# A change to a kernel

A Trainium2 kernel in raw Bass. Each change is traced through the code before it is run; then its result is given, and at the end why.

## The inputs

From the reference program:

~~~python
D_MODEL = 1024
BATCH = 1
SEQ = 512
DEPTH = 1
HEAD_DIM = 64
ATT_WIDTH = D_MODEL // 2
RWKV_WIDTH = D_MODEL - ATT_WIDTH
ATT_HEADS = ATT_WIDTH // HEAD_DIM
RWKV_HEADS = RWKV_WIDTH // HEAD_DIM
MIX_WIDTH = ATT_WIDTH + RWKV_WIDTH
DILATED_PATTERNS = ((128, 1), (512, 4), (2048, 16))
DECAY_LORA = 64
AAA_LORA = 64
GATE_LORA = 128
SHIFT_WIDTH = 3 * RWKV_WIDTH + DECAY_LORA + AAA_LORA + GATE_LORA
IN_WIDTH = 3 * ATT_WIDTH + SHIFT_WIDTH
PEER_N_KEYS = 128
PEER_N_EXPERTS = PEER_N_KEYS * PEER_N_KEYS
PEER_HEADS = 8
PEER_KEY_DIM = 256
PEER_TOPK = 16
PEER_TOKEN_BLOCK = 128
NORM_EPS = 1e-6
LNX_EPS = 64e-5
MASK_VALUE = -1e30
RET_W = 3 * D_MODEL // 8
RET_HEADS = RET_W // HEAD_DIM
HGRN_W = 3 * D_MODEL // 8
HGRN_HEADS = HGRN_W // HEAD_DIM
HGRN_DK = HEAD_DIM
GLA_W = D_MODEL // 4
GLA_HEADS = GLA_W // HEAD_DIM
GLA_DK = HEAD_DIM // 2
GLA_QK = GLA_HEADS * GLA_DK
GLA_GATE_RANK = 16
GLA_TAU = 16.0
D_MIX = RET_W + HGRN_W + GLA_W
CHUNK = 64
ROPE_BASE = 10000.0
def setup_inputs(seed=0):
    out = dict(first_inputs(seed))
    for name, value in second_inputs(seed + 1).items():
        if name != "x":
            out[name + "_2"] = value
    return out
def setup_inputs(seed=0):
    import zlib
    import numpy as np
    out = dict(_drawn_inputs(seed))
    spreads = {}
    factors = {'norm1_g': 4.017,
     'q_norm_g': 8.0,
     'k_norm_g': 8.0,
     'w_decay_up': 6.894,
     'k_k': 3.93,
     'k_a': 3.237,
     'lnx_g': 8.0,
     'lnx_b': 8.0,
     'norm2_g': 8.0,
     'peer_w_query': 3.061,
     'peer_sub_keys1': 3.006,
     'peer_sub_keys2': 3.229,
     'peer_u': 3.38,
     'peer_v': 3.004,
     'norm_mix_2': 5.812,
     'norm_ffn_2': 6.405,
     'ret_norm_2': 8.0,
     'hgrn_norm_2': 8.0,
     'gla_ba_2': 8.0,
     'gla_norm_2': 8.0,
     'router_group_b_2': 8.0,
     'router_expert_b_2': 34.868,
     'norm_final_2': 8.861}
    for name, (base, spread) in spreads.items():
        noise = np.random.default_rng([zlib.crc32(name.encode()), seed]).standard_normal(out[name].shape)
        drawn = base * np.exp(spread * noise) if base else spread * noise
        out[name] = jnp.asarray(drawn.astype(out[name].dtype))
    for name, factor in factors.items():
        out[name] = (out[name] * factor).astype(out[name].dtype)
    return out
~~~

## The kernel

This version passes the check below. Parts that the changes do not touch are left out, as marked.

~~~python
from contextlib import ExitStack
import math
import numpy as np
import concourse.bass as bass
from concourse import mybir
ALU = mybir.AluOpType
ACT = mybir.ActivationFunctionType
AX = mybir.AxisListType
F32 = mybir.dt.float32
F32R = mybir.dt.float32r
I32 = mybir.dt.int32
U32 = mybir.dt.uint32
P = 128
S = 512
TT = S // P
D = 1024
KD = D // P
HD = 64
# ... lines 19 to 25 left out
MOE_RING = 2
# ... lines 27 to 41 left out
RC = 64
# ... lines 43 to 93 left out
class Core:
    def __init__(self, nc, dram, ctx):
        self.nc, self.dram, self.ctx = nc, dram, ctx
        self.names = {}
        self.bank = [ctx.enter_context(nc.psum_tensor(f"bank{i}", [P, S], F32)) for i in range(8)]
    def sb(self, name, shape, dt=F32, ctx=None, side=None):
        n = self.names[name] = self.names.get(name, 0) + 1
        name = name if n == 1 else f"{name}_{n}"
        return (ctx or self.ctx).enter_context(self.nc.sbuf_tensor(name, shape, dt, side=side))
    def sems(self, ctx, *names):
        found = [ctx.enter_context(self.nc.semaphore(n)) for n in names]
        self.clear(found)
        return found if len(found) > 1 else found[0]
    def clear(self, sems):
        with self.nc.Block() as block:
            @block.sync
            def _(sp):
                for s in sems:
                    sp.sem_clear(s)
# ... lines 113 to 127 left out
RING = 3
class WeightRing:
    def __init__(self, core, items):
        self.core, self.items, self.issued = core, items, 0
        self.memory = ExitStack()
        self.slots = core.sb("weight_slots", [P, RING, KD * S], ctx=self.memory, side="right")
        self.loaded = [core.ctx.enter_context(core.nc.semaphore(f"weight_loaded{i}")) for i in range(RING)]
# ... lines 135 to 150 left out
            def _(sp):
                for i in range(max(0, self.issued - RING), self.issued):
                    self.arrived(sp, i)
# ... lines 154 to 160 left out
    core.x = core.sb("x", [P, KD, S])
    core.vec = core.sb("vec", [P, NVEC])
    core.ident = core.sb("ident", [P, P])
    core.ones = core.sb("ones", [P, P])
    core.headones = core.sb("headones", [P, P])
    core.cond = core.sb("cond", [P, 2 * KD])
    core.mod = core.sb("mod", [P, 12 * KD])
    core.gain = core.sb("gain", [P, 4 * KD])
    core.dispatched = nc.dram_tensor("dispatched", (MOE_TILES * MOE_T, D), F32, kind="Internal").ap()
    core.answered = nc.dram_tensor("answered", (MOE_TILES * MOE_T, D), F32, kind="Internal").ap()
# ... lines 171 to 176 left out
            def _(sp):
                sp.dma_start(core.vec[:, :], core.dram["vec"]).then_inc(in_loaded, 16)
                m.load(sp, m.SLOTS)
            @block.scalar
            def _(act):
                act.dma_start(core.ident[:, :], core.dram["ident"]).then_inc(in_loaded, 16)
                act.dma_start(core.ones[:, :], core.dram["ones"]).then_inc(in_loaded, 16)
                act.dma_start(core.headones[:, :], core.dram["headones"]).then_inc(in_loaded, 16)
                act.wait_ge(in_loaded, 64)
                act.activation(core.cond[:, :], core.vec[:, 0:2 * KD], ACT.Silu)
class Modulation:
    SLOTS, SUMS, BANK = 3, 3, 5
    ITEMS, NEEDED = 24, 4
    def __init__(self, core, st):
        self.core, self.issued = core, 0
        self.w = core.sb("mod_w", [P, self.SLOTS, KD, S], ctx=st)
        self.acc = core.sb("mod_acc", [P, self.SUMS, 2, S], ctx=st)
        self.weighed, self.acc_ready, self.summed, self.added = core.sems(st, "mod_weighed", "mod_acc_ready", "mod_summed", "mod_added")
        self.loaded = [core.ctx.enter_context(core.nc.semaphore(f"mod_loaded{i}")) for i in range(self.SLOTS)]
# ... lines 196 to 224 left out
    def finish(self, dve, lo, hi, norms):
        core = self.core
# ... lines 227 to 232 left out
        for j in norms:
            scale = 48 * (j // 2) + 24 * (j % 2) + 8
# ... lines 235 to 242 left out
        def _(sp):
            m.load(sp, m.NEEDED)
            sp.dma_start(core.x[:, :, :], core.dram["xT"].rearrange("(k p) t -> p k t", p=P)).then_inc(x_loaded, 16)
            core.ring.load(sp, 1)
            m.load(sp, m.NEEDED + m.SLOTS)
            core.ring.load(sp, RING)
            sp.wait_ge(x_loaded, 16)
        @block.tensor
        def _(pe):
            for n in range(m.NEEDED):
                m.on_tensor(pe, n)
        @block.vector
        def _(dve):
            for n in range(m.NEEDED):
                m.on_vector(dve, n)
            m.finish(dve, 0, m.NEEDED, [0])
def stage_norm(core, out, gain, shift):
    nc, x, total = core.nc, core.x, core.bank[0]
    with ExitStack() as st:
        rms = core.sb("rms", [P, S], ctx=st)
        squared, summed, rooted, scaled, shifted = core.sems(
# ... lines 264 to 266 left out
            def _(act):
                for k in range(KD):
                    act.activation(out[:, k, :], x[:, k, :], ACT.Square).then_inc(squared, 1)
                act.wait_ge(summed, 1)
                act.activation(rms[:, :], total[:, :], ACT.Sqrt, scale=1.0 / D, bias=1e-6).then_inc(rooted, 1)
                if shift is not None:
                    for k in range(KD):
                        act.wait_ge(scaled, k + 2)
                        act.activation(out[:, k, :], out[:, k, :], ACT.Identity, bias=shift[:, k:k + 1]).then_inc(shifted, 1)
            @block.tensor
            def _(pe):
                for k in range(KD):
                    pe.wait_ge(squared, k + 1)
                    mm = pe.matmul(total[:, :], core.ones[:, :], out[:, k, :], start=k == 0, stop=k == KD - 1)
                mm.then_inc(summed, 1)
            @block.vector
            def _(dve):
                dve.wait_ge(rooted, 1)
                dve.reciprocal(rms[:, :], rms[:, :]).then_inc(scaled, 1)
                dve.wait_ge(scaled, 1)
                for k in range(KD):
                    dve.scalar_tensor_tensor(out=out[:, k, :], in0=x[:, k, :], scalar=gain[:, k:k + 1], in1=rms[:, :],
                                             op0=ALU.mult, op1=ALU.mult).then_inc(scaled, 1)
# ... lines 290 to 298 left out
def stage_project_first(core, first, plan, rhs, m):
    nc, ring = core.nc, core.ring
    units = [(i, kind) + tile for i, (kind, tiles) in enumerate(tiles_of(core, first, plan)) for tile in tiles]
    NB, LAG = 5, 2
    with ExitStack() as st:
        bank_full, emptied = core.sems(st, "bank_full", "act_emptied")
        with nc.Block() as block:
            @block.sync
            def _(sp):
                ring.load(sp, first + len(plan) + RING)
# ... lines 309 to 330 left out
            def _(act):
                for u, (_, kind, f, rows, width, evac) in enumerate(units):
                    act.wait_ge(bank_full, u + 1)
                    evac(act, core.bank[u % NB][0:rows, 0:width], f).then_inc(emptied, 1)
                    m.load(act, m.NEEDED + u + 1 + m.SLOTS)
            @block.vector
            def _(dve):
                for u in range(len(units)):
                    m.on_vector(dve, m.NEEDED + u)
def stage_project(core, first, plan, rhs, only_dve=False):
# ... lines 341 to 366 left out
            def _(sp):
                ring.load(sp, first + len(plan) + RING)
# ... lines 369 to 381 left out
            def _(dve):
                def lower(i, k):
                    c, w = i * KD + k, ring.view(first + i)
                    dve.wait_ge(w_upper, c + 1)
                    dve.tensor_tensor(w_lo[:, c % CH, 0:w.shape[2]], w[:, k, :], w_hi[:, c % CH, 0:w.shape[2]].bitcast(F32),
                                      ALU.subtract).then_inc(w_split, 1)
                by_chunk(dve, lower, lambda f: not on_act(f), dve_emptied)
            @block.gpsimd
            def _(pool):
                for k in range(KD):
                    pool.wait_ge(r_upper, k + 1)
                    pool.tensor_tensor(r_lo[:, k, :], rhs[:, k, :], r_hi[:, k, :].bitcast(F32), ALU.subtract).then_inc(r_split, 1)
# ... lines 394 to 423 left out
def stage_attention(core, qk, v, att):
    nc = core.nc
    with ExitStack() as st:
# ... lines 427 to 442 left out
        sems = core.sems(st, *names)
# ... lines 444 to 447 left out
            def _(sp):
                sp.dma_start(dist[:, :, :], core.dram["dist"]).then_inc(tables, 16)
                sp.dma_start(count[:, :, :], core.dram["count"]).then_inc(tables, 16)
                sp.dma_start(slopes[:, :], core.dram["slopes"]).then_inc(tables, 16)
                rows = core.dispatched.rearrange("(n p) d -> p n d", p=P)
                for n in range(0, rows.shape[1], KD // 2):
                    m = min(KD // 2, rows.shape[1] - n)
                    sp.dma_start(rows[:, n:n + m, :], core.x[:, 0:2 * m, :].rearrange("p k t -> p (k t)").rearrange("p (n d) -> p n d", d=D)).then_inc(slots_filled, 16)
                sp.wait_ge(tables, 48)
        n_fills = -(-(core.dispatched.shape[0] // P) // (KD // 2))
        UNITS = [(h, i) for h in range(2) for i in range(TT)]
        with nc.Fori(0, 4) as pair:
            core.clear(sems)
            with nc.Block() as block:
                @block.gpsimd
                def _(pool):
                    pool.tensor_copy(kn[:, :], flat(qk[:, bass.ds(pair + 4, 1), :])).then_inc(k_staged, 1)
                    pool.tensor_copy(vs[:, :, :], v[:, :, bass.ds(pair * P, P)]).then_inc(v_staged, 1)
                @block.scalar
                def _(act):
# ... lines 468 to 472 left out
                    for h in range(2):
                        act.activation(qn[:, h, :], flat(qk[:, bass.ds(pair, 1), :]), ACT.Copy,
                                       scale=core.headones[:, HD * h:HD * h + 1]).then_inc(q_staged, 1)
# ... lines 476 to 553 left out
            def _(sp):
                sp.wait_ge(slots_filled, 16 * n_fills)
def inputs_to_dram(inputs):
    a = {k: np.asarray(v) for k, v in inputs.items()}
    cols = []
# ... lines 559 to 564 left out
    dram = {"vec": np.concatenate(cols, 1), "xT": a["x"][0].T, "positions": a["positions_2"]}
    for name, src in (("ada_w", "ada_w"), ("ada_w2", "w_ada_2"), ("w_in", "w_in"), ("w_in2", "w_in_2"), ("w_out", "w_out"),
                      ("w_out2", "w_out_2"), ("w_query", "peer_w_query"), ("g_up", "g_up"), ("wa2", "gla_wa2_2")):
        dram[name] = rows(src)
# ... lines 569 to 581 left out
def build(nc, dram, out):
    with ExitStack() as ctx:
        core = Core(nc, dram, ctx)
# ... lines 585 to 587 left out
        core.ring = WeightRing(core, cuts(dram["w_in"], IN1) + cuts(dram["w_out"], [512] * 2)
                               + cuts(dram["w_query"], [512] * 4) + cuts(dram["w_in2"], IN2)
                               + cuts(dram["w_out2"], [512] * 2))
        allocate(core)
        mixed = core.sb("mixed", [P, KD, S])
# ... lines 593 to 595 left out
def first_block(core, first, mixed):
    with ExitStack() as st:
        zr = core.sb("zr", [P, 14, S], ctx=st)
        with ExitStack() as s2:
# ... lines 600 to 602 left out
            with ExitStack() as s3:
# ... lines 604 to 607 left out
                stage_project_first(core, first, [("T", [copy_to(lambda f: qk[:, f, :])] * 4), ("T", [copy_to(lambda f: qk[:, 4 + f, :])] * 4),
                                                  ("N", copy_to(lambda t: v[:, t, :]))], h, m)
                stage_shifted(core, first + 3, h, zr, qk, m)
            stage_attention(core, qk, v, mixed)
        stage_rwkv(core, zr, mixed)
    stage_residual(core, first + 7, mixed, core.mod[:, 16:24])
    stage_peer(core, first + 9, mixed)
def stage_shifted(core, first, h, zr, qk, m):
    nc, ring = core.nc, core.ring
    N = 14
    with ExitStack() as st:
        stay = core.sb("stay", [P, N], ctx=st)
        gains = core.sb("qk_gains", [P, 2], ctx=st)
        sq = core.sb("qk_sq", [P, 2, S], ctx=st)
        stay_ready, gains_ready, bank_full, stayed, left, emptied = core.sems(
            st, "stay_ready", "gains_ready", "bank_full", "stayed", "left", "emptied")
        squared, summed, rooted, inverted, normed = core.sems(st, "squared", "summed", "rooted", "inverted", "normed")
        NQ = 8
        NB = 5
        item = lambda u: m.ITEMS - N + u
        done = m.NEEDED + 12
        with nc.Block() as block:
            @block.sync
            def _(sp):
                ring.load(sp, first + 4)
            @block.tensor
            def _(pe):
                for u in range(N):
                    ring.arrived(pe, first + u // 4)
                    if u >= NB:
                        pe.wait_ge(emptied, u - NB + 1)
                    w = ring.view(first + u // 4)
                    for k in range(KD):
                        mm = pe.matmul(core.bank[u % NB][:, :], w[:, k, (u % 4) * P:(u % 4) * P + P], h[:, k, :],
                                       start=k == 0, stop=k == KD - 1)
                    mm.then_inc(bank_full, 1)
                    if u % 4 == 3 or u == N - 1:
                        pe.wait_ge(bank_full, u + 1)
                        pe.sem_inc(ring.used, 1)
                    if u < NQ:
                        pe.wait_ge(squared, u + 1)
                        if u >= 2:
                            pe.wait_ge(rooted, u - 1)
                        pe.matmul(core.bank[6 + u % 2][:, :], core.headones[:, :], sq[:, u % 2, :], start=True, stop=True).then_inc(summed, 1)
# ... lines 652 to 655 left out
            def _(act):
                def square(j):
                    if j >= 2:
                        act.wait_ge(normed, j - 1)
                    act.activation(sq[:, j % 2, :], qk[:, j, :], ACT.Square).then_inc(squared, 1)
                def root(j):
                    act.wait_ge(summed, j + 1)
                    act.activation(sq[:, j % 2, :], core.bank[6 + j % 2][:, :], ACT.Sqrt, scale=1.0 / HD, bias=1e-6).then_inc(rooted, 1)
# ... lines 664 to 666 left out
                for u in range(N):
# ... lines 668 to 671 left out
                    act.wait_ge(bank_full, u + 1)
                    act.activation(zr[:, u, :], core.bank[u % NB][:, :], ACT.Copy, scale=stay[:, u:u + 1]).then_inc(stayed, 1)
# ... lines 674 to 676 left out
            def _(dve):
# ... lines 678 to 680 left out
                dve.tensor_scalar(gains[:, 0:1], core.col("q_norm_g"), HD ** -0.5, None, ALU.mult).then_inc(gains_ready, 1)
                dve.tensor_copy(gains[:, 1:2], core.col("k_norm_g")).then_inc(gains_ready, 1)
                dve.wait_ge(gains_ready, 2)
                def normalise(j):
                    dve.wait_ge(rooted, j + 1)
                    dve.reciprocal(sq[:, j % 2, :], sq[:, j % 2, :]).then_inc(inverted, 1)
                    dve.wait_ge(inverted, j + 1)
                    dve.scalar_tensor_tensor(out=qk[:, j, :], in0=qk[:, j, :], scalar=gains[:, j // 4:j // 4 + 1], in1=sq[:, j % 2, :],
                                             op0=ALU.mult, op1=ALU.mult).then_inc(normed, 1)
                for u in range(N):
                    if 1 <= u <= NQ:
                        normalise(u - 1)
                    ps = core.bank[u % NB]
                    dve.wait_ge(stayed, u + 1)
                    dve.scalar_tensor_tensor(out=zr[:, u, 1:S], in0=ps[:, 0:S - 1], scalar=core.col("mu_prev", u),
                                             in1=zr[:, u, 1:S], op0=ALU.mult, op1=ALU.add).then_inc(left, 1)
                    dve.wait_ge(left, u + 1)
                    dve.scalar_tensor_tensor(out=zr[:, u, 0:S - 1], in0=ps[:, 1:S], scalar=core.col("mu_next", u),
                                             in1=zr[:, u, 0:S - 1], op0=ALU.mult, op1=ALU.add).then_inc(emptied, 1)
# ... lines 700 to 702 left out
def stage_rwkv(core, zr, mixed):
    nc = core.nc
    R, K, V = 0, 4, 8
    with ExitStack() as st:
        sig = core.sb("decay_sig", [P, 8, S], ctx=st)
        a = core.sb("a", [P, 8, S], ctx=st)
        kk = core.sb("kk", [P, 4, S], ctx=st)
        sel = core.sb("rwkv_cols", [P, 4, 6], ctx=st)
        restart = core.sb("restart", [P, S], ctx=st)
        stage_rwkv_inputs(core, zr, sig, a, kk, sel, restart)
        stage_rwkv_scan(core, zr, sig, a, kk, sel, restart, mixed)
        stage_rwkv_output(core, zr, a, sel, mixed)
def stage_rwkv_inputs(core, zr, sig, a, kk, sel, restart):
    nc = core.nc
# ... lines 717 to 767 stand in the diff
                    dve.tensor_copy(sel[:, :, i], core.col(name, 0, 4))
                dve.tensor_scalar(sel[:, :, 1], core.col("k_a", 0, 4), -1.0, 1.0, ALU.mult, ALU.add)
# ... lines 770 to 780 stand in the diff
    ROUNDS, NC, NL = 8, S // RC, len(RLEVELS)
    lam = NEG_LOG_DECAY
    with ExitStack() as st:
        masks = core.sb("rwkv_masks", [P, 2 * (2 + NL), RC], ctx=st)
        picks = core.sb("rwkv_picks", [P, 6, RC], U32, ctx=st)
        eye = core.sb("rwkv_eye", [P, RC], ctx=st)
        total = core.sb("rwkv_total", [P, NC], ctx=st)
        step = core.sb("rwkv_step", [P, 2, NC], ctx=st)
        held = core.sb("rwkv_held", [P, 2, HD], ctx=st)
        work = core.sb("rwkv_work", [P, 21, S], ctx=st)
        lent = core.ring.slots[:, :, :].rearrange("p r (j t) -> p (r j) t", t=S)
        place = [work[:, i, :] for i in range(21)] + [lent[:, i, :] for i in range(8 * RING)]
        e1, e2, p_at, p_prev, p_inv, alpha, beta, kappa = place[0:8]
# ... lines 794 to 801 left out
        (tables, eyes, summed, raised, ops_dve, ops_pool, turned, turn_out, grams, gram_out, xs_full, xs_out, z_full, z_out, w_full, w_out,
         end_full, end_out, gain_out, u_full, u_out, s_full, state_out, held_out, y_full, y_copied, y_added) = core.sems(
# ... lines 804 to 810 left out
        half_rows = lambda j: slice(HD * j, HD * j + HD)
# ... lines 812 to 830 left out
        with nc.Block() as block:
            @block.sync
            def _(sp):
                sp.dma_start(masks[:, :, :], core.dram["rw_masks"]).then_inc(tables, 16)
                sp.dma_start(picks[:, :, :], core.dram["rw_picks"]).then_inc(tables, 16)
                sp.dma_start(eye[:, :], core.dram["rw_eye"]).then_inc(tables, 16)
                sp.wait_ge(tables, 48)
            @block.vector
            def _(dve):
                def prelude(n, part):
# ... lines 841 to 843 left out
                    if part == 0:
                        dve.tensor_tensor_scan(e1, restart[:, :], decay, 0.0, ALU.mult, ALU.add).then_inc(summed, 1)
# ... lines 846 to 853 left out
                    elif part == 2:
# ... lines 855 to 858 left out
                        dve.tensor_scalar(kappa, a[:, 4 * d + f, :], sel[:, f, 0:1], sel[:, f, 1:2], ALU.mult, ALU.add).then_inc(summed, 1)
                        dve.wait_ge(summed, at + 6)
                        dve.tensor_tensor(kappa, kappa, zr[:, K + f, :], ALU.mult).then_inc(summed, 1)
                    elif part == 3:
                        dve.wait_ge(raised, 4 * n + 1)
                        dve.scalar_tensor_tensor(out=alpha, in0=kk[:, f, :], scalar=-1.0, in1=p_prev, op0=ALU.mult, op1=ALU.mult).then_inc(ops_dve, 1)
# ... lines 865 to 891 left out
                def chain(n, hs):
# ... lines 893 to 908 left out
                    else:
                        dve.wait_ge(u_full, 7 * n + k)
                        dve.tensor_tensor(u_sb[:, mine], U_BANK[:, 0:HD], y0[:, mine], ALU.add).then_inc(u_out, 1)
# ... lines 912 to 961 left out
            def _(pool):
                def rates(n):
# ... lines 964 to 982 left out
            def _(act):
                def decays(n, part):
# ... lines 985 to 991 left out
                    else:
                        act.activation(p_inv, at, ACT.Exp, scale=-sign).then_inc(raised, 1)
                        act.wait_ge(summed, 7 * n + 5)
                        act.activation(step[:, n % 2, 0:NC - 1], step[:, n % 2, 0:NC - 1], ACT.Exp, scale=-0.5 * lam).then_inc(raised, 1)
                def copy_y(n):
                    if n >= 0 and not rev_of(n):
                        act.wait_ge(y_full, n + 1)
                        act.activation(mixed[:, 4 + pair_of(n), :], Y_BANK[:, :], ACT.Copy).then_inc(y_copied, 1)
# ... lines 1000 to 1027 left out
            def _(pe):
# ... lines 1029 to 1150 left out
                    chain(n - 1, 9)
                    for l in range(NL):
                        z_products(n, l)
                        if l < 2:
                            chain(n - 1, 10 + 2 * l)
                        else:
                            y_products(n - 1, range(3 * (l - 2), min(3 * (l - 2) + 3, NC)))
                        w_products(n, l)
                        if l < 2:
                            chain(n - 1, 11 + 2 * l)
                    end_products(n)
                for hs in range(14):
                    chain(ROUNDS - 1, hs)
# ... lines 1164 to 1242 stand in the diff
        def f(eng, psum, t):
            k = 4 * half + t
            return eng.scalar_tensor_tensor(out=x[:, k, :], in0=psum, scalar=gate[:, k:k + 1], in1=x[:, k, :],
                                            op0=ALU.mult, op1=ALU.add)
        return f
    stage_project(core, first, [("T", [evac(0)] * 4), ("T", [evac(1)] * 4)], src, only_dve=True)
def stage_peer(core, first, mixed):
    nc = core.nc
    h2 = mixed
    with ExitStack() as st:
        idx = core.sb("expert_idx", [P, TT, HK], U32, ctx=st)
        gates = core.sb("expert_gate", [P, TT, HK], ctx=st)
        q = core.sb("peer_q", [P, 2 * PEER_HEADS, S], ctx=st)
        stage_norm(core, h2, core.gain[:, 8:16], core.mod[:, 24:32])
        stage_project(core, first, [("T", [copy_to(lambda f, i=i: q[:, 4 * i + f, :])] * 4) for i in range(4)], h2)
# ... lines 1258 to 1260 left out
        stage_peer_experts(core, sc, idx, gates, hN, mixed, q)
def stage_peer_scores(core, q, h2, sc, hN):
    nc, bank = core.nc, core.bank
    with ExitStack() as st:
        keys = core.sb("peer_keys", [P, 2 * N_KEYS], ctx=st)
        keys_loaded, bank_full, act_emptied, dve_emptied = core.sems(st, "keys_loaded", "bank_full", "act_emptied", "dve_emptied")
        units = [("turn", i, g, 0) for i in range(TT) for g in range(2)]
        units += [("score", i, g, half) for i in range(TT) for half in range(2) for g in range(2)]
        def dest(unit):
# ... lines 1270 to 1274 left out
        with nc.Block() as block:
            @block.sync
            def _(sp):
                sp.dma_start(keys[:, :], core.dram["keys"]).then_inc(keys_loaded, 16)
                sp.wait_ge(keys_loaded, 16)
            @block.tensor
            def _(pe):
                for u, (kind, i, g, half) in enumerate(units):
# ... lines 1283 to 1286 left out
                    for j in range(4):
                        out = bank[u % 6][:, j * P:j * P + P]
                        if kind == "turn":
                            mm = pe.transpose(out, h2[:, 4 * g + j, i * P:i * P + P], core.ident[:, :])
# ... lines 1291 to 1293 left out
                    mm.then_inc(bank_full, 1)
            @block.scalar
            def _(act):
                for u in range(0, len(units), 2):
                    act.wait_ge(bank_full, u + 1)
                    act.activation(dest(units[u]), bank[u % 6][:, :], ACT.Copy).then_inc(act_emptied, 1)
            @block.vector
            def _(dve):
                for u in range(1, len(units), 2):
                    dve.wait_ge(bank_full, u + 1)
                    dve.tensor_copy(dest(units[u]), bank[u % 6][:, :]).then_inc(dve_emptied, 1)
class TopKeys:
    LOWEST = -3.0e38
    PARTS = 16
    def __init__(self, core, st, sc, idx, gates, scratch, iota):
        self.sc, self.idx, self.gates, self.iota = sc, idx, gates, iota
        self.step, self.gate, self.near_ready, self.near_raised, self.head_ready = core.sems(
            st, "topk_step", "topk_gate", "near_ready", "near_raised", "head_ready")
        self.steps = 0
        self.row = scratch[:, 0, 0:2 * N_KEYS].rearrange("p (a n) -> p a n", a=2)
# ... lines 1314 to 1323 left out
    def part_of_head(self, dve, g, part):
# ... lines 1325 to 1331 left out
        def gated():
            settled()
            dve.sem_inc(self.gate, 1)
        def first_max(values, v):
            gated()
            for r in range(len(v)):
                do(dve.max(v[r][:, 0:8], values[r]))
        def without(values, v, others):
            gated()
            for r in range(len(v)):
                do(dve.match_replace(others[r], v[r][:, 0:8], values[r], self.LOWEST))
        def first_places(values, v, where):
            gated()
            for r in range(len(v)):
                do(dve.max_index(where[r][:, 0:8], v[r][:, 0:8], values[r]))
        def second_max(others, v):
            gated()
# ... lines 1349 to 1416 left out
def stage_peer_experts(core, sc, idx, gates, hN, scratch, queries):
    nc, bank, x = core.nc, core.bank, core.x
    SLOTS, PAIR = 8, 2
# ... lines 1420 to 1423 left out
    with ExitStack() as st:
# ... lines 1425 to 1434 left out
        slot_free, pool_gate, dotted, gelued, weighed, diagonal, y_copied, y_turned, x_added, iota_loaded = core.sems(st, *names)
        arrived = [core.ctx.enter_context(nc.semaphore(f"rows_arrived{j}")) for j in range(SLOTS)]
        core.clear(arrived)
        with nc.Block() as block:
            @block.sync
            def _(sp):
                sp.dma_start(iota[:, :], core.dram["iota16"]).then_inc(iota_loaded, 16)
                sp.wait_ge(iota_loaded, 16)
# ... lines 1443 to 1481 left out
            def _(act):
# ... lines 1483 to 1490 left out
                for pair in range(N // PAIR):
# ... lines 1492 to 1500 left out
                    for i in range(PAIR):
                        if n >= SLOTS:
                            act.wait_ge(diagonal, n - SLOTS + i + 1)
                        act.activation(weight[:, j + i:j + i + 1], act_out[:, j + i:j + i + 1], ACT.Identity,
                                       scale=gates[:, t, column + i:column + i + 1]).then_inc(weighed, 1)
# ... lines 1506 to 1557 left out
def stage_mixer(core, zt, zg, v, mixed, lent):
    nc, bank = core.nc, core.bank
    NC, NL = S // RC, len(MIX_LEVELS)
# ... lines 1561 to 1567 left out
    with ExitStack() as st:
# ... lines 1569 to 1586 left out
        low, u, turns, restart = mixed[:, 0:3, :], mixed[:, 3:6, :], mixed[:, 6, :], mixed[:, 7, :]
        sq = [zg[:, 0, :], zg[:, 1, :], zg[:, 2, :], zg[:, 9, :], zg[:, 10, :], zg[:, 3, :], zg[:, 4, :], zg[:, 5, :]]
        ROWS = [3, 4, 5, 6, 7, 0, 1, 2]
# ... lines 1590 to 1620 left out
        with nc.Block() as block:
# ... lines 1622 to 1787 left out
            def _(dve):
# ... lines 1789 to 1817 left out
                def merge(g, j):
                    for n in pairs(g):
# ... lines 1820 to 1828 left out
                        else:
# ... lines 1830 to 1832 left out
                            which = columns(picks[:, j, :], m, 1).unsqueeze(1).to_broadcast([P, NC, RC // (2 * m), m])
# ... lines 1834 to 1848 left out
                def scale(j):
                    row = mixed[:, ROWS[j], :]
# ... lines 1851 to 1854 left out
                def gate(j):
                    row = mixed[:, ROWS[j], :]
                    dve.wait_ge(gates_raised, 3)
                    dve.wait_ge(scaled, j + 1)
                    dve.tensor_tensor(row, row, gates[j], ALU.mult).then_inc(gated, 1)
# ... lines 1860 to 2079 left out
def stage_route(core, h, hN, place, weight, expert_row, first_weights):
    nc, bank = core.nc, core.bank
    NR = N_GROUPS + N_EXPERTS
    with ExitStack() as st:
# ... lines 2084 to 2101 left out
        either = core.sb("expert_either", [P, TT, N_EXPERTS], ctx=st)
# ... lines 2103 to 2112 left out
        loaded, scored, h_turned, h_copied, step_sem, g_shifted, g_raised, e_shifted, e_raised, chosen_done, ranked = core.sems(
# ... lines 2114 to 2118 left out
            def _(sp):
                sp.dma_start(w[:, :, :], core.dram["router_w"].rearrange("(k p) n -> p k n", p=P)).then_inc(loaded, 16)
                sp.dma_start(b[:, :], core.dram["router_b"].rearrange("a n -> (a n)").partition_broadcast(P)).then_inc(loaded, 16)
                sp.dma_start(iota[:, :], core.dram["iota16"]).then_inc(loaded, 16)
                sp.dma_start(earlier[:, :], core.dram["earlier"]).then_inc(loaded, 16)
                sp.dma_start(table[:, :], core.dram["dispatch"]).then_inc(loaded, 16)
                sp.wait_ge(loaded, 80)
                first_weights(sp)
# ... lines 2127 to 2150 left out
            def _(act):
                act.wait_ge(g_shifted, 1)
                act.activation(ex[:, :, :], ex[:, :, :], ACT.Exp).then_inc(g_raised, 1)
                act.wait_ge(e_shifted, 1)
                act.activation(weight[:, :, 1], weight[:, :, 1], ACT.Exp).then_inc(e_raised, 1)
                for u in range(2 * TT):
                    i, half = divmod(u, 2)
                    act.wait_ge(h_turned, u + 1)
                    act.activation(hN[:, i, half * S:half * S + S], bank[2 + u % 4][:, :], ACT.Copy).then_inc(h_copied, 1)
# ... lines 2160 to 2245 left out
                def _(pool):
                    pool.tensor_copy(spot[:, :, :, 0], place[:, :, :]).then_inc(spotted, 1)
                    pool.wait_ge(spotted, 1)
                    for i in range(TT):
                        for j in range(2):
                            pool.indirect_dma_start(core.dispatched, bass.IndirectOffsetOnAxis(spot[:, i, j, :], 0),
                                                    hN[:, i, :], None).then_inc(dispatched, 16)
                    pool.wait_ge(dispatched, 2 * TT * 16)
        stage_experts(core, expert_row, weights, w_arrived)
        stage_combine(core, place, weight)
def stage_experts(core, expert_row, weights, w_arrived):
    nc, bank, T, N = core.nc, core.bank, MOE_T, MOE_TILES
# ... lines 2258 to 2264 left out
    with ExitStack() as st:
# ... lines 2266 to 2277 left out
        stored = [core.ctx.enter_context(nc.semaphore(f"tile_stored{s}")) for s in range(MOE_RING)]
# ... lines 2279 to 2457 left out
def stage_combine(core, place, weight):
    nc, bank, x = core.nc, core.bank, core.x
    gate = core.mod[:, 88:96]
    with ExitStack() as st:
        rows = core.sb("answers", [P, TT, 2, D], ctx=st)
        spot = core.sb("spot_then", [P, TT, 2, 1], U32, ctx=st)
        spotted, weighed, y_turned, x_added = core.sems(st, "spotted", "weighed", "y_turned", "x_added")
# ... lines 2465 to 2468 left out
            def _(pool):
                pool.tensor_copy(spot[:, :, :, 0], place[:, :, :]).then_inc(spotted, 1)
                pool.wait_ge(spotted, 1)
                for i in range(TT):
                    for j in range(2):
                        pool.indirect_dma_start(rows[:, i, j, :], None, core.answered,
                                                bass.IndirectOffsetOnAxis(spot[:, i, j, :], 0)).then_inc(arrived[i], 16)
# ... lines 2476 to 2490 left out
            def _(pe):
                for i in range(TT):
                    pe.wait_ge(weighed, 2 * i + 2)
                    for half in range(2):
                        if i >= 2:
                            pe.wait_ge(x_added, KD * (i - 2) + 4 * half + 4)
                        for k in range(4):
                            mm = pe.transpose(bank[(2 * i + half) % 4][:, k * P:k * P + P],
                                              rows[:, i, 0, (4 * half + k) * P:(4 * half + k + 1) * P], core.ident[:, :])
                        mm.then_inc(y_turned, 1)
def stage_output(core, buf, out):
    nc = core.nc
    stage_norm(core, buf, core.col("norm_final_2", 0, 8), None)
    stored = core.sems(core.ctx, "stored")
    with nc.Block() as block:
        @block.sync
        def _(sp):
            sp.dma_start(out.rearrange("(k p) t -> p k t", p=P), buf[:, :, :]).then_inc(stored, 16)
            sp.wait_ge(stored, 16)
# ... lines 2510 to 2514 left out
    dram = {k[3:]: nc.dram_tensor(k, a.shape, mybir.dt.from_np(a.dtype), kind="ExternalInput").ap() for k, a in arrays.items()}
# ... lines 2516 to 2519 left out
~~~

## The check

Each version is built for the chip and then run in the instruction-level simulator with its race detector on. The run must end, and the outputs must be finite and agree with the reference within bounds. A version can fail by a data race, a semaphore race, a deadlock, NaN or inf, wrong values, a read of memory that it has not written, or a refusal by the build. The simulator fills memory that was never written with NaN and refuses most reads of bytes that still belong to an earlier tile. The race detector takes semaphore waits and drains, with what follows from them, as order. Queue order serves between TensorE's matmuls and transposes, except in the row-tile case below; on another engine it does not order a compute instruction's write after an earlier compute instruction's read, whatever the distance. It also counts as data races, when nothing orders them, two engines on one PSUM bank and 32-partition quadrant, reads included; two matmuls from different row tiles of one tiling mode into one bank and quadrant; and two Pool instructions in which different Q7 cores both read or both write the same 16 partitions, the cores being counted from each operand's start partition. A wait on an engine's compute instruction covers its earlier compute instructions. Most reads of SBUF or PSUM bytes last written under another tensor's name are refused, padding included.

## Change 1, to the kernel above

~~~diff
--- before.py
+++ after.py
@@ -717,51 +717,56 @@
     with ExitStack() as st:
         lora = core.sb("lora", [P, 2, 2 * S], ctx=st)
         low = core.sb("low", [P, S], ctx=st)
-        sq = core.sb("kk_sq", [P, 2, S], ctx=st)
-        lora_zeroed = core.sems(st, "lora_zeroed")
-        loaded, squashed, bank_full, emptied, made, squared, kk_full, clamped, rooted, inverted = core.sems(
-            st, "lora_loaded", "squashed", "bank_full", "emptied", "kk_made", "squared", "kk_full", "clamped", "rooted", "inverted")
+        sq = core.sb("kk_sq", [P, 4, S], ctx=st)
+        lora_zeroed, loaded, restart_loaded, squashed, bank_full, emptied, made, squared, kk_full, clamped, logged, inverted = core.sems(
+            st, "lora_zeroed", "lora_loaded", "restart_loaded", "squashed", "bank_full", "emptied", "kk_made", "squared", "kk_full", "clamped", "logged",
+            "inverted")
         UNITS = [(d, f, which) for d in range(2) for f in range(4) for which in range(2)]
+        NB = 4
         with nc.Block() as block:
             @block.sync
             def _(sp):
                 sp.dma_start(lora[0:HD, 0, :], core.dram["decay_up"]).then_inc(loaded, 16)
                 sp.dma_start(lora[HD:P, 1, :], core.dram["a_up"]).then_inc(loaded, 16)
-                sp.dma_start(restart[:, :], core.dram["rw_restart"]).then_inc(loaded, 16)
-                sp.wait_ge(loaded, 48)
+                sp.dma_start(restart[:, :], core.dram["rw_restart"]).then_inc(restart_loaded, 16)
+                sp.wait_ge(loaded, 32)
+                sp.wait_ge(restart_loaded, 16)
+            @block.gpsimd
+            def _(pool):
+                pool.memset(lora[HD:P, 0, :], 0.0).then_inc(lora_zeroed, 1)
+                pool.memset(lora[0:HD, 1, :], 0.0).then_inc(lora_zeroed, 1)
             @block.scalar
             def _(act):
                 act.activation(low[0:HD, :], zr[0:HD, 12, :], ACT.Tanh).then_inc(squashed, 1)
                 act.activation(low[HD:P, :], zr[HD:P, 12, :], ACT.Copy).then_inc(squashed, 1)
+                for f in range(4):
+                    act.wait_ge(made, f + 1)
+                    act.activation(sq[:, f, :], kk[:, f, :], ACT.Square).then_inc(squared, 1)
                 for u, (d, f, which) in enumerate(UNITS):
                     act.wait_ge(bank_full, u + 1)
                     dest, bias = (sig, "w_decay0") if which == 0 else (a, "a_gate0")
-                    act.activation(dest[:, 4 * d + f, :], core.bank[u % 6][:, :], ACT.Sigmoid,
+                    act.activation(dest[:, 4 * d + f, :], core.bank[u % NB][:, :], ACT.Sigmoid,
                                    bias=core.col(bias, 4 * d + f)).then_inc(emptied, 1)
+                act.wait_ge(clamped, 4)
+                act.activation(sq[:, :, :], sq[:, :, :], ACT.Ln).then_inc(logged, 1)
+                act.wait_ge(logged, 1)
                 for f in range(4):
-                    act.wait_ge(made, f + 1)
-                    if f >= 2:
-                        act.wait_ge(inverted, 2 * f - 2)
-                    act.activation(sq[:, f % 2, :], kk[:, f, :], ACT.Square).then_inc(squared, 1)
-                    act.wait_ge(clamped, f + 1)
-                    act.activation(sq[:, f % 2, :], sq[:, f % 2, :], ACT.Sqrt).then_inc(rooted, 1)
+                    act.activation(sq[:, f, :], sq[:, f, :], ACT.Exp, scale=-0.5).then_inc(inverted, 1)
             @block.tensor
             def _(pe):
-                pe.wait_ge(loaded, 48)
+                for f in range(4):
+                    pe.wait_ge(squared, f + 1)
+                    pe.matmul(core.bank[NB + f][:, :], core.headones[:, :], sq[:, f, :], start=True, stop=True).then_inc(kk_full, 1)
+                pe.wait_ge(loaded, 32)
                 pe.wait_ge(squashed, 2)
                 pe.wait_ge(lora_zeroed, 2)
                 for u, (d, f, which) in enumerate(UNITS):
-                    if u >= 6:
-                        pe.wait_ge(emptied, u - 5)
-                    pe.matmul(core.bank[u % 6][:, :], lora[:, which, d * S + f * P:d * S + f * P + P], low[:, :],
+                    if u >= NB:
+                        pe.wait_ge(emptied, u - NB + 1)
+                    pe.matmul(core.bank[u % NB][:, :], lora[:, which, d * S + f * P:d * S + f * P + P], low[:, :],
                               start=True, stop=True).then_inc(bank_full, 1)
-                for f in range(4):
-                    pe.wait_ge(squared, f + 1)
-                    pe.matmul(core.bank[6 + f % 2][:, :], core.headones[:, :], sq[:, f % 2, :], start=True, stop=True).then_inc(kk_full, 1)
             @block.vector
             def _(dve):
-                dve.memset(lora[HD:P, 0, :], 0.0).then_inc(lora_zeroed, 1)
-                dve.memset(lora[0:HD, 1, :], 0.0).then_inc(lora_zeroed, 1)
                 for f in range(4):
                     dve.tensor_scalar(kk[:, f, :], zr[:, 4 + f, :], core.col("k_k", f), None, ALU.mult).then_inc(made, 1)
                 for i, name in ((0, "k_a"), (3, "r_k"), (4, "lnx_g"), (5, "lnx_b")):
@@ -770,11 +775,10 @@
                 dve.tensor_scalar(sel[:, :, 2], core.col("k_a", 0, 4), 0.5, None, ALU.mult)
                 for f in range(4):
                     dve.wait_ge(kk_full, f + 1)
-                    dve.tensor_scalar(sq[:, f % 2, :], core.bank[6 + f % 2][:, :], 1e-12, None, ALU.max).then_inc(clamped, 1)
-                    dve.wait_ge(rooted, f + 1)
-                    dve.reciprocal(sq[:, f % 2, :], sq[:, f % 2, :]).then_inc(inverted, 1)
-                    dve.wait_ge(inverted, 2 * f + 1)
-                    dve.tensor_tensor(kk[:, f, :], kk[:, f, :], sq[:, f % 2, :], ALU.mult).then_inc(inverted, 1)
+                    dve.tensor_scalar(sq[:, f, :], core.bank[NB + f][:, :], 1e-12, None, ALU.max).then_inc(clamped, 1)
+                for f in range(4):
+                    dve.wait_ge(inverted, f + 1)
+                    dve.tensor_tensor(kk[:, f, :], kk[:, f, :], sq[:, f, :], ALU.mult)
 def stage_rwkv_scan(core, zr, sig, a, kk, sel, restart, mixed):
     nc, bank = core.nc, core.bank
     R, K, V = 0, 4, 8
@@ -1164,79 +1168,120 @@
                 y_products(ROUNDS - 1, range(NC))
 def stage_rwkv_output(core, zr, a, sel, mixed):
     nc, bank = core.nc, core.bank
+    FULL = 4
+    ON_DVE = 1
     with ExitStack() as st:
         gate_in = core.sb("gate_in", [P, S], ctx=st)
         g_up = core.sb("g_up", [P, S], ctx=st)
-        g_w = core.sb("g_w", [P, P], ctx=st)
-        yc = core.sb("yc", [P, S], ctx=st)
-        sq = core.sb("y_sq", [P, S], ctx=st)
-        bonus = core.sb("bonus", [P, S], ctx=st)
-        cols = core.sb("out_cols", [P, 6], ctx=st)
-        sems = core.sems(st, "g_loaded", "cols_staged", "gate_staged", "y_summed", "centred", "squared", "sq_summed", "rooted",
-                         "inverted", "normed", "rates", "weighed", "b_summed", "bonused", "added", "gated", "stored")
-        (g_loaded, cols_staged, gate_staged, y_summed, centred, squared, sq_summed, rooted, inverted, normed, rates, weighed,
-         b_summed, bonused, added, gated, stored) = sems
+        centre = core.sb("centre", [P, P], ctx=st)
+        sq = core.sb("y_sq", [P, FULL, S], ctx=st)
+        bonus = core.sb("bonus", [P, FULL, S], ctx=st)
+        cols = core.sb("out_cols", [P, FULL, 2], ctx=st)
+        (g_loaded, gate_squashed, centre_made, cols_made, y_centred, squared, sq_summed, logged, inverted, rated, scaled, keyed, weighed,
+         b_summed, bonused, normed, added, g_full, stored, first_keyed, first_weighed) = core.sems(
+            st, "g_loaded", "gate_squashed", "centre_made", "cols_made", "y_centred", "squared", "sq_summed", "logged", "inverted", "rated", "scaled",
+            "keyed", "weighed", "b_summed", "bonused", "normed", "added", "g_full", "stored", "first_keyed", "first_weighed")
+        sum_bank = lambda f: bank[4 + f % 2]
+        bonus_bank = lambda f: bank[6 + f % 2]
+        gate_bank = lambda f: bank[4 + f % 2]
         with nc.Block() as block:
             @block.sync
             def _(sp):
                 sp.dma_start(g_up[:, :], core.dram["g_up"]).then_inc(g_loaded, 16)
                 core.ring.load(sp, core.ring.issued + RING)
                 sp.wait_ge(g_loaded, 16)
+            @block.gpsimd
+            def _(pool):
+                for f in range(FULL):
+                    pool.tensor_tensor(bonus[:, f, :], a[:, f, :], a[:, f + 4, :], ALU.add).then_inc(rated, 1)
+                    if f >= ON_DVE:
+                        pool.wait_ge(scaled, f + 1)
+                        pool.tensor_tensor(bonus[:, f, :], bonus[:, f, :], zr[:, 4 + f, :], ALU.mult).then_inc(keyed, 1)
+                        pool.wait_ge(keyed, f - ON_DVE + 1)
+                        pool.tensor_tensor(bonus[:, f, :], bonus[:, f, :], zr[:, f, :], ALU.mult).then_inc(weighed, 1)
             @block.scalar
             def _(act):
-                act.activation(gate_in[:, :], zr[:, 13, :], ACT.Sigmoid)
-        with nc.Fori(0, 4) as f:
-            core.clear(sems)
-            row = lambda t, first: t[:, bass.ds(f + first, 1), :].rearrange("p a t -> p (a t)")
-            with nc.Block() as block:
-                @block.tensor
-                def _(pe):
-                    pe.matmul(bank[0][:, :], core.headones[:, :], row(mixed, 4), start=True, stop=True).then_inc(y_summed, 1)
-                    pe.wait_ge(gate_staged, 1)
-                    pe.matmul(bank[3][:, :], g_w[:, :], gate_in[:, :], start=True, stop=True).then_inc(gated, 1)
-                    pe.wait_ge(squared, 1)
-                    pe.matmul(bank[1][:, :], core.headones[:, :], sq[:, :], start=True, stop=True).then_inc(sq_summed, 1)
-                    pe.wait_ge(weighed, 4)
-                    pe.matmul(bank[2][:, :], core.headones[:, :], bonus[:, :], start=True, stop=True).then_inc(b_summed, 1)
-                @block.gpsimd
-                def _(pool):
-                    pool.tensor_tensor(bonus[:, :], row(a, 0), row(a, 4), ALU.add).then_inc(rates, 1)
-                    pool.tensor_copy(g_w[:, :], g_up[:, bass.ds(f * P, P)]).then_inc(gate_staged, 1)
-                @block.scalar
-                def _(act):
-                    act.wait_ge(centred, 1)
-                    act.activation(sq[:, :], yc[:, :], ACT.Square).then_inc(squared, 1)
-                    act.wait_ge(sq_summed, 1)
-                    act.activation(sq[:, :], bank[1][:, :], ACT.Sqrt, scale=1.0 / HD, bias=64e-5).then_inc(rooted, 1)
-                @block.vector
-                def _(dve):
-                    dve.tensor_copy(cols[:, :], row(sel, 0)).then_inc(cols_staged, 1)
-                    dve.wait_ge(y_summed, 1)
-                    dve.scalar_tensor_tensor(out=yc[:, :], in0=bank[0][:, :], scalar=-1.0 / HD, in1=row(mixed, 4),
-                                             op0=ALU.mult, op1=ALU.add).then_inc(centred, 1)
-                    dve.wait_ge(cols_staged, 1)
-                    dve.wait_ge(rates, 1)
-                    dve.tensor_scalar(bonus[:, :], bonus[:, :], cols[:, 2:3], cols[:, 1:2], ALU.mult, ALU.add).then_inc(weighed, 1)
-                    dve.wait_ge(weighed, 1)
-                    dve.tensor_tensor(bonus[:, :], bonus[:, :], row(zr, 4), ALU.mult).then_inc(weighed, 1)
-                    dve.wait_ge(weighed, 2)
-                    dve.scalar_tensor_tensor(out=bonus[:, :], in0=bonus[:, :], scalar=cols[:, 3:4], in1=row(zr, 0),
-                                             op0=ALU.mult, op1=ALU.mult).then_inc(weighed, 1)
-                    dve.wait_ge(rooted, 1)
-                    dve.wait_ge(weighed, 3)
-                    dve.reciprocal(sq[:, :], sq[:, :]).then_inc(weighed, 1)
-                    dve.wait_ge(weighed, 4)
-                    dve.scalar_tensor_tensor(out=yc[:, :], in0=yc[:, :], scalar=cols[:, 4:5], in1=sq[:, :],
+                act.activation(gate_in[:, :], zr[:, 13, :], ACT.Sigmoid).then_inc(gate_squashed, 1)
+                act.wait_ge(cols_made, 2)
+                def rate(f):
+                    act.wait_ge(rated, f + 1)
+                    act.activation(bonus[:, f, :], bonus[:, f, :], ACT.Identity, scale=cols[:, f, 0:1], bias=cols[:, f, 1:2]).then_inc(scaled, 1)
+                for f in range(FULL):
+                    if f < 2:
+                        rate(f)
+                    act.wait_ge(y_centred, f + 1)
+                    act.activation(sq[:, f, :], bank[f][:, :], ACT.Square).then_inc(squared, 1)
+                for f in range(FULL):
+                    act.wait_ge(sq_summed, f + 1)
+                    act.activation(sq[:, f, :], sum_bank(f)[:, :], ACT.Ln, scale=1.0 / HD, bias=64e-5).then_inc(logged, 1)
+                    if f < 2:
+                        rate(f + 2)
+                for f in range(FULL):
+                    act.wait_ge(logged, f + 1)
+                    act.activation(sq[:, f, :], sq[:, f, :], ACT.Exp, scale=-0.5).then_inc(inverted, 1)
+            @block.tensor
+            def _(pe):
+                def bonus_sum(f):
+                    if f < ON_DVE:
+                        pe.wait_ge(first_weighed, f + 1)
+                    else:
+                        pe.wait_ge(weighed, f - ON_DVE + 1)
+                    if f >= 2:
+                        pe.wait_ge(bonused, f - 1)
+                    pe.matmul(bonus_bank(f)[:, :], core.headones[:, :], bonus[:, f, :], start=True, stop=True).then_inc(b_summed, 1)
+                def gate(f):
+                    if f < 2:
+                        pe.wait_ge(logged, f + 3)
+                    else:
+                        pe.wait_ge(stored, f - 1)
+                    pe.matmul(gate_bank(f)[:, :], g_up[:, f * P:f * P + P], gate_in[:, :], start=True, stop=True).then_inc(g_full, 1)
+                pe.wait_ge(centre_made, 1)
+                for f in range(FULL):
+                    pe.matmul(bank[f][:, :], centre[:, :], mixed[:, 4 + f, :], start=True, stop=True).then_inc(y_centred, 1)
+                for f in range(FULL):
+                    pe.wait_ge(squared, f + 1)
+                    if f >= 2:
+                        pe.wait_ge(logged, f - 1)
+                    pe.matmul(sum_bank(f)[:, :], core.headones[:, :], sq[:, f, :], start=True, stop=True).then_inc(sq_summed, 1)
+                bonus_sum(0)
+                bonus_sum(1)
+                pe.wait_ge(gate_squashed, 1)
+                pe.wait_ge(g_loaded, 16)
+                gate(0)
+                gate(1)
+                bonus_sum(2)
+                gate(2)
+                bonus_sum(3)
+                gate(3)
+            @block.vector
+            def _(dve):
+                dve.scalar_tensor_tensor(out=centre[:, :], in0=core.headones[:, :], scalar=-1.0 / HD, in1=core.ident[:, :],
+                                         op0=ALU.mult, op1=ALU.add).then_inc(centre_made, 1)
+                dve.tensor_tensor(cols[:, :, 0], sel[:, :, 2], sel[:, :, 3], ALU.mult).then_inc(cols_made, 1)
+                dve.tensor_tensor(cols[:, :, 1], sel[:, :, 1], sel[:, :, 3], ALU.mult).then_inc(cols_made, 1)
+                for f in range(ON_DVE):
+                    dve.wait_ge(scaled, f + 1)
+                    dve.tensor_tensor(bonus[:, f, :], bonus[:, f, :], zr[:, 4 + f, :], ALU.mult).then_inc(first_keyed, 1)
+                    dve.wait_ge(first_keyed, f + 1)
+                    dve.tensor_tensor(bonus[:, f, :], bonus[:, f, :], zr[:, f, :], ALU.mult).then_inc(first_weighed, 1)
+                def bonus_of(f):
+                    dve.wait_ge(b_summed, f + 1)
+                    dve.tensor_tensor(bonus[:, f, :], bonus_bank(f)[:, :], zr[:, 8 + f, :], ALU.mult).then_inc(bonused, 1)
+                bonus_of(0)
+                bonus_of(1)
+                for f in range(FULL):
+                    dve.wait_ge(inverted, f + 1)
+                    dve.scalar_tensor_tensor(out=sq[:, f, :], in0=bank[f][:, :], scalar=sel[:, f, 4:5], in1=sq[:, f, :],
                                              op0=ALU.mult, op1=ALU.mult).then_inc(normed, 1)
-                    dve.wait_ge(b_summed, 1)
-                    dve.tensor_tensor(bonus[:, :], bank[2][:, :], row(zr, 8), ALU.mult).then_inc(bonused, 1)
-                    dve.wait_ge(normed, 1)
-                    dve.wait_ge(bonused, 1)
-                    dve.scalar_tensor_tensor(out=yc[:, :], in0=yc[:, :], scalar=cols[:, 5:6], in1=bonus[:, :],
+                    if f + 2 < FULL:
+                        bonus_of(f + 2)
+                    dve.wait_ge(normed, f + 1)
+                    dve.wait_ge(bonused, f + 1)
+                    dve.scalar_tensor_tensor(out=sq[:, f, :], in0=sq[:, f, :], scalar=sel[:, f, 5:6], in1=bonus[:, f, :],
                                              op0=ALU.add, op1=ALU.add).then_inc(added, 1)
-                    dve.wait_ge(added, 1)
-                    dve.wait_ge(gated, 1)
-                    dve.tensor_tensor(row(mixed, 4), bank[3][:, :], yc[:, :], ALU.mult).then_inc(stored, 1)
+                    dve.wait_ge(added, f + 1)
+                    dve.wait_ge(g_full, f + 1)
+                    dve.tensor_tensor(mixed[:, 4 + f, :], gate_bank(f)[:, :], sq[:, f, :], ALU.mult).then_inc(stored, 1)
 def stage_residual(core, first, src, gate):
     x = core.x
     def evac(half):
~~~

### Trace

**Step 1: the hunks in order.**
- Inputs, buffers: `sq` becomes `[P, 4, S]`. One `sems` call makes 12 semaphores, with `restart_loaded` and `logged` new and `rooted` gone. `NB = 4`.
- Inputs, SP: `restart` counts on its own semaphore, and `loaded` totals 32.
- Inputs, Pool: takes over the two `lora` memsets from DVE.
- Inputs, ACT: squares move first, sigmoids read banks 0-3, then Ln and Exp(-0.5) run on `sq`.
- Inputs, PE: head sums go first into banks 4-7, then the 16 LoRA products go into banks 0-3.
- Inputs, DVE: clamps four rows, then multiplies `kk`.
- Output: the `Fori` is unrolled into one block. `centre`, four-row `sq` and `bonus`, and `cols [P,4,2]` are new, with 21 semaphores and all 8 banks.

**Step 2: names and space.** The inputs tuple and its strings both number 12, in the same order. The output tuple runs from `g_loaded` to `first_weighed`, 21 names against 21 strings, also in order. Input scratch is 8 + 2 + 8 = 18 KiB per partition. Output scratch is 2 + 2 + 0.5 + 8 + 8 KiB plus `cols`. Both occupy the place where the scan puts `work`, 21 x 2 KiB = 42 KiB, so the peak does not move.

**Step 3: lora.** Are all bytes written before PE reads them? DMAs fill `[0:HD, 0, :]` and `[HD:P, 1, :]`, and memsets fill the other two halves. PE waits `loaded` 32, which is both DMAs in full, and `lora_zeroed` 2, which is both memsets. The restart DMA no longer adds to `loaded`, so it cannot stand in for either. With cores counted from the start partition, core 0 writes 64-79 in one memset and 0-15 in the other. No 16-partition group is shared.

**Step 4: kk sums.** For f=0, DVE makes `kk[:,0,:]` (`made` 1), ACT squares it (`squared` 1), PE fills bank 4 (`kk_full` 1), and DVE clamps into `sq[:,0,:]`. The clamp overwrites what PE read, and `kk_full` orders it. For f=3 the same holds with bank 7 and value 4. Banks 4-7 are each written once and read by DVE only, while ACT reads only banks 0-3. Bank 0 is reused at u=4 after `emptied` 1, and at u=15 bank 3 waits for `emptied` 12, which is u=11.

**Step 5: ACT in place.** Does the wide Ln race with earlier squares? `act.wait_ge(clamped, 4)` follows DVE, which followed PE, which followed each square. Exp waits `logged` 1. DVE then waits `inverted` f+1, so the write of `kk` also comes after ACT's read of it and after its own `made` write. That last `kk` product carries no increment and its readers are in the next block. The removed code likewise left `gate_in` without an increment for PE in a later block, and passed, so the printed code relies on the block end as an order.

**Step 6: cycle in the inputs?** PE now needs `squared` before any LoRA work. ACT reaches its squares after two unblocked activations and waits only on `made`, which DVE gives with no wait. DVE waits on `kk_full`, which PE gives. ACT then needs `bank_full`, which PE gives after the sums. No loop forms.

**Step 7: arithmetic.** max(s, 1e-12) to the power -1/2 is computed as exp(-0.5 ln s). At the floor this is exp(13.8), about 1e6 and finite. In the output, `centre` is identity minus headones/64, symmetric, so the product is y minus its head mean. Variance is scaled by 1/64 and 64e-5 is added before Ln, so the argument is positive. The old bonus was ((a0+a1)*sel2+sel1)*k*r_k*r. The new `cols` hold sel2*sel3 and sel1*sel3, with sel3 = r_k, giving the same product. ACT evaluates `func(scale * in + bias)` with per-partition operands, as the Trainium skill's page "ScalarE: Activation LUTs" states.

**Step 8: output banks.** Banks 0-3: PE writes once, ACT squares after `y_centred`, and DVE reads after `inverted` f+1, which follows that square. Banks 4/5: sum(2) waits `logged` 1 and sum(3) waits 2. gate(0) reuses bank 4 after `logged` 3, the read of sum 2, and gate(1) reuses bank 5 after `logged` 4. gate(2) waits `stored` 1 and gate(3) waits 2. Banks 6/7: bonus_sum(2) waits `bonused` 1 and bonus_sum(3) waits 2. PE and its readers never meet, in the bank-by-quadrant sense that the skill's PSUM page warns about.

**Step 9: bonus rows.** Row 0: Pool adds (`rated` 1), ACT scales (`scaled` 1), DVE multiplies twice with `first_keyed` 1 between, PE waits `first_weighed` 1. Row 1: Pool waits `scaled` 2, then `keyed` 1 before the second product, and PE waits `weighed` 1. Row 3: `scaled` 4, `keyed` 3, `weighed` 3. DVE overwrites each row after `b_summed`, hence after PE's read and Pool's chain. Each semaphore is raised by one engine only. Pool touches no PSUM and every operand starts at partition 0, so cores keep their own partitions.

**Step 10: sq and mixed.** ACT's Ln overwrites `sq[:,f,:]` after `sq_summed` f+1, and Exp waits `logged` f+1. DVE waits `inverted`, then `normed`, then `added` before successive uses. The store into `mixed[:, 4+f, :]` follows PE's centring read through `inverted` f+1. `gate_in` and `g_up` are guarded by `gate_squashed` and `g_loaded` 16. The `sel` columns were all written two blocks earlier.

**Step 11: deadlock in the output?** ACT's rate(0) and rate(1) need `rated` 1 and 2. Pool gives `rated` 2 before it waits for `scaled` 2. rate(2) comes after Ln(0), which needs only square(0) and PE's first sum. rate(3) needs `rated` 4, after Pool finishes row 2 with `scaled` 3, already given.
PE's bonus_sum(2) comes after gate(1), and DVE is then in f=0 at `bonus_of(2)`, needing `b_summed` 3. PE's waits there are `weighed` 2 and `bonused` 1, both already met. DVE then stores row 0, which frees gate(2). In f=1 DVE needs `b_summed` 4: PE passes gate(2) on `stored` 1 and bonus_sum(3) on `weighed` 3 and `bonused` 2. Row 1's store frees gate(3). Every queue empties.

**Step 12: operands.** `scalar_tensor_tensor` takes one PSUM tensor and one SBUF tensor, and SBUF pairs start in the same quadrant. Matmul outputs are 512 fp32, one bank. `ring.load` keeps its old call. Its body is left out.

**Step 13: weighing.** No fault was found. The riskiest access is gate(0)'s write into bank 4 while ACT reads sums, closed by `pe.wait_ge(logged, f + 3)`. The remaining risk is small rounding shifts from Ln and Exp. The forecast is a pass.

Verdict before the run: it passes the check (chance of passing: 88 in 100).

### Result

The version passed the check. It also gave the right result on a Trainium2 chip.

## Why change 1 passed

A near version failed with a semaphore race:

~~~text
SemaphoreRace: Pool (I-7926) increments semaphore 198:keyed from 1 to 2 and is not ordered after DVE (I-8020)'s wait for it >= 1, which can be met by DVE (I-8018) (incremented it to 1) and also by this update: on hardware the wait may pass after either.
~~~

From that version to this one:

~~~diff
--- before.py
+++ after.py
@@ -1170,5 +1170,5 @@
     nc, bank = core.nc, core.bank
     FULL = 4
-    PAIRS_ON_DVE = (0,)
+    ON_DVE = 1
     with ExitStack() as st:
         gate_in = core.sb("gate_in", [P, S], ctx=st)
@@ -1179,7 +1179,7 @@
         cols = core.sb("out_cols", [P, FULL, 2], ctx=st)
         (g_loaded, gate_squashed, centre_made, cols_made, y_centred, squared, sq_summed, logged, inverted, rated, scaled, keyed, weighed,
-         b_summed, bonused, normed, added, g_full, stored) = core.sems(
+         b_summed, bonused, normed, added, g_full, stored, first_keyed, first_weighed) = core.sems(
             st, "g_loaded", "gate_squashed", "centre_made", "cols_made", "y_centred", "squared", "sq_summed", "logged", "inverted", "rated", "scaled",
-            "keyed", "weighed", "b_summed", "bonused", "normed", "added", "g_full", "stored")
+            "keyed", "weighed", "b_summed", "bonused", "normed", "added", "g_full", "stored", "first_keyed", "first_weighed")
         sum_bank = lambda f: bank[4 + f % 2]
         bonus_bank = lambda f: bank[6 + f % 2]
@@ -1195,8 +1195,8 @@
                 for f in range(FULL):
                     pool.tensor_tensor(bonus[:, f, :], a[:, f, :], a[:, f + 4, :], ALU.add).then_inc(rated, 1)
-                    if f not in PAIRS_ON_DVE:
+                    if f >= ON_DVE:
                         pool.wait_ge(scaled, f + 1)
                         pool.tensor_tensor(bonus[:, f, :], bonus[:, f, :], zr[:, 4 + f, :], ALU.mult).then_inc(keyed, 1)
-                        pool.wait_ge(keyed, f + 1)
+                        pool.wait_ge(keyed, f - ON_DVE + 1)
                         pool.tensor_tensor(bonus[:, f, :], bonus[:, f, :], zr[:, f, :], ALU.mult).then_inc(weighed, 1)
             @block.scalar
@@ -1223,5 +1223,8 @@
             def _(pe):
                 def bonus_sum(f):
-                    pe.wait_ge(weighed, f + 1)
+                    if f < ON_DVE:
+                        pe.wait_ge(first_weighed, f + 1)
+                    else:
+                        pe.wait_ge(weighed, f - ON_DVE + 1)
                     if f >= 2:
                         pe.wait_ge(bonused, f - 1)
@@ -1257,9 +1260,9 @@
                 dve.tensor_tensor(cols[:, :, 0], sel[:, :, 2], sel[:, :, 3], ALU.mult).then_inc(cols_made, 1)
                 dve.tensor_tensor(cols[:, :, 1], sel[:, :, 1], sel[:, :, 3], ALU.mult).then_inc(cols_made, 1)
-                for f in PAIRS_ON_DVE:
+                for f in range(ON_DVE):
                     dve.wait_ge(scaled, f + 1)
-                    dve.tensor_tensor(bonus[:, f, :], bonus[:, f, :], zr[:, 4 + f, :], ALU.mult).then_inc(keyed, 1)
-                    dve.wait_ge(keyed, f + 1)
-                    dve.tensor_tensor(bonus[:, f, :], bonus[:, f, :], zr[:, f, :], ALU.mult).then_inc(weighed, 1)
+                    dve.tensor_tensor(bonus[:, f, :], bonus[:, f, :], zr[:, 4 + f, :], ALU.mult).then_inc(first_keyed, 1)
+                    dve.wait_ge(first_keyed, f + 1)
+                    dve.tensor_tensor(bonus[:, f, :], bonus[:, f, :], zr[:, f, :], ALU.mult).then_inc(first_weighed, 1)
                 def bonus_of(f):
                     dve.wait_ge(b_summed, f + 1)
~~~

The bonus product is where this could most easily break: DVE does row 0 and Pool does rows 1 to 3, with nothing ordering one against the other. In the near version both engines raised `keyed`. DVE raised it after its first product and then waited `keyed` >= 1. Pool, held only by `scaled` 2, raised it for row 1. The message names that pair: Pool's increment from 1 to 2 is not ordered after DVE's wait, and nothing orders it after DVE's own increment either, so either increment can meet the wait. DVE could then read `bonus[:, 0, :]` before its own product had landed.

The passing lines prevent this with `.then_inc(first_keyed, 1)` and `dve.wait_ge(first_keyed, f + 1)` on DVE, while Pool waits `keyed` at `f - ON_DVE + 1`. The shared `weighed` had the same form, and PE's wait is now split between `first_weighed` and `weighed`. Each of these waits counts increments from one engine only. The deciding rule, that a wait must not be meetable by a different, unordered increment, comes from the message.

The reused banks hold as well: gate 0 enters bank 4 after `logged` 3, and gates 2 and 3 wait for `stored` 1 and 2.

The trace in hindsight. The forecast was right. Step 9 decided it: it ran rows 0, 1 and 3 through `first_keyed`, `keyed` and `weighed` and noted that each semaphore is raised by one engine only, which is the property the near version lacked. Step 11 has one false phrase: rate(2) after Ln(0) "needs only square(0) and PE's first sum". ACT issues all four squares before Ln(0), so `y_centred` 4 must be reached too. PE raises it before any sum, so no cycle follows. The pass settles the remaining doubt about rounding from Ln and Exp within the check's bounds.

To carry over. When rows of one loop are split between two engines, check that no wait on a semaphore raised by both can be met by a different, unordered increment, and recount each wait for the rows its own engine handles.
